# A change to a kernel

A Trainium2 kernel in raw Bass. Each change is traced through the code before it is run; then its result is given, and at the end why.

## The inputs

From the reference program:

~~~python
D_MODEL = 1024
BATCH = 1
SEQ = 256
DEPTH = 2
DEC_BATCH = 8
DEC_SEQ = 4
PAST_LEN = 256
PAGE_SIZE = 128
N_HEADS = 8
HEAD_DIM = D_MODEL // N_HEADS
IDX_HEADS = 8
IDX_DIM = 64
IDX_TOPK = 256
IDX_QBLOCK = 64
ATTN_SCALE = HEAD_DIM ** -0.5
ATTN_SPLITS = (N_HEADS * HEAD_DIM,
               2 * N_HEADS * HEAD_DIM,
               3 * N_HEADS * HEAD_DIM,
               3 * N_HEADS * HEAD_DIM + IDX_HEADS * IDX_DIM,
               3 * N_HEADS * HEAD_DIM + IDX_HEADS * IDX_DIM + IDX_DIM)
ATTN_IN = 3 * N_HEADS * HEAD_DIM + IDX_HEADS * IDX_DIM + IDX_DIM + IDX_HEADS
GM_CHUNK = 128
GM_WIDTH = D_MODEL
GM_GROUPS = 8
GM_GROUP_DIM = GM_WIDTH // GM_GROUPS
D_FF = 2816
N_EXPERTS = 8
TOP_K_EXPERTS = 2
D_FF_EXPERT = 3584
N_ATTN_LAYERS = (DEPTH + 1) // 2
N_GMLP_LAYERS = DEPTH // 2
EPS = 1e-6
NEG = -1e30
kernel_name = 'dsa_gmlp_hybrid_step'
~~~

The reference program's inputs, by name, type and shape:

~~~text
x_prompt: float32 [1, 256, 1024]
x_sample: float32 [8, 4, 1024]
cache_k: float32 [1, 20, 128, 8, 128]
cache_v: float32 [1, 20, 128, 8, 128]
cache_kidx: float32 [1, 20, 128, 64]
page_table: int32 [8, 2]
norm_mix: float32 [2, 1024]
norm_ffn: float32 [2, 1024]
attn_w_in: float32 [1, 1024, 3656]
attn_g_q: float32 [1, 128]
attn_g_k: float32 [1, 128]
attn_g_kidx: float32 [1, 64]
attn_w_out: float32 [1, 1024, 1024]
gm_w_in: float32 [1, 1024, 2048]
gm_ln_g: float32 [1, 1024]
gm_ln_b: float32 [1, 1024]
gm_w_s: float32 [1, 8, 128, 128]
gm_b_s: float32 [1, 8, 128]
gm_w_out: float32 [1, 1024, 1024]
ffn_w_gate: float32 [1, 1024, 2816]
ffn_w_up: float32 [1, 1024, 2816]
ffn_w_down: float32 [1, 2816, 1024]
moe_w_router: float32 [1, 1024, 8]
moe_w_gate: float32 [1, 8, 1024, 3584]
moe_w_up: float32 [1, 8, 1024, 3584]
moe_w_down: float32 [1, 8, 3584, 1024]
~~~

## The kernel

This version passes the check below. Parts that the changes do not touch are left out, as marked.

~~~python
import itertools
from contextlib import ExitStack
import concourse.bass as bass
from concourse import mybir
from concourse.alu_op_type import AluOpType as ALU
F32 = mybir.dt.float32
F32R = mybir.dt.float32r
I32 = mybir.dt.int32
ACT = mybir.ActivationFunctionType
AX = mybir.AxisListType
P = 128
D = 1024
# ... lines 13 to 15 left out
NS = NSEQ * TS
T = NP + NS
ROWS = [P, P, NS]
H, HD = 8, 128
# ... lines 20 to 26 left out
E = 8
CH = 512
NCH = DFE // CH
SLOT = KD * CH
RING = 7
# ... lines 32 to 36 left out
MAXBLK = (T + P - 1) // P
ITEMS = E * MAXBLK
# ... lines 39 to 43 left out
GATE, UP, DOWN = range(3)
# ... lines 45 to 54 left out
U0 = 2 * RING
class Bank:
    def __init__(self, banks, full, freed):
        self.banks, self.full_sem, self.freed_sem = banks, full, freed
# ... lines 59 to 62 left out
    def ap(self, name):
        return self.banks[self.index[name] % len(self.banks)]
    def full(self, name):
        return self.full_sem, self.index[name] + 1
    def freed(self, name):
        n = self.index[name]
        who = self.order[n]
        return self.freed_sem[who], self.order[:n + 1].count(who)
# ... lines 71 to 77 left out
def build(nc, a, out):
    ctx = ExitStack()
    def sem(name):
        return ctx.enter_context(nc.semaphore(name))
    def sb(name, shape, dt=F32, stack=None):
        return (stack or ctx).enter_context(nc.sbuf_tensor(name, shape, dt))
    def both(name, shape, stack=None):
        with ExitStack() as under:
            bits12 = sb(name + "_r", shape, F32R, stack=under)
        return sb(name, shape, stack=stack), bits12
# ... lines 88 to 101 left out
    iota = sb("iota", [P, P])
# ... lines 103 to 192 left out
    moe = ExitStack()
    wqh = sb("wqh", [P, NH, HALF], F32R, stack=moe)
    assert NH * HALF >= 2 * KD * T + 1024
    htok = sb("htok", [P, 5, D], F32R, stack=moe)
    sel = sb("sel", [P, 3, E], stack=moe)
    slot_of = sb("slot_of", [P, 3, ITEMS + 1], stack=moe)
    comb = sb("comb", [P, 3, ITEMS + 1], stack=moe)
    cnt_i = sb("cnt_i", [1, 1], I32, stack=moe)
    pick = sb("pick", [P, 3, P], F32R, stack=moe)
# ... lines 202 to 208 stand in the diff
    lg = sb("lg", [P, 3, 2 * E], stack=route)
    wk = sb("wk", [P, 3, 2 * E], stack=route)
    r8 = sb("r8", [P, 3, 8], stack=route)
    l8 = sb("l8", [P, 3, 8], stack=route)
    ex = sb("ex", [P, 3, E], stack=route)
    cden = sb("cden", [P, 3, 4], stack=route)
    pos = sb("pos", [P, 3, E], stack=route)
    cnt = sb("cnt", [P, 8], stack=route)
    route.close()
    heTl = sb("heTl", [P, CH], F32R, stack=moe)
    he = sb("he", [P, CH], stack=moe)
    xtok = sb("xtok", [P, 3, D], stack=moe)
    router_only = ExitStack()
    uT = sb("uT", [P, KD, T], stack=router_only)
    squares = sb("squares", [P, 3, CH], stack=router_only)
    wr = sb("wr", [P, KD, E], stack=router_only)
    wrg = sb("wrg", [P, KD, E], stack=router_only)
# ... lines 226 to 234 stand in the diff
    A = Bank(banks[0:6], a_full, {"act": a_act, "dve": a_dve})
    B = Bank(banks[6:8], b_full, {"act": b_act, "dve": b_dve})
    w_in = [sem(f"w_in{i}") for i in range(RING)]
    x_in = [sem(f"x_in{i}") for i in range(3)]
    par_in, pt_in, kip_in, gm_in, wr_in, ws_in = (sem(n) for n in
        ("par_in", "pt_in", "kip_in", "gm_in", "wr_in", "ws_in"))
    const, zeros, chain, achain, pchain = (sem(n) for n in ("const", "zeros", "chain", "achain", "pchain"))
    sq_act, sq_dve, root, h_ready = (sem(n) for n in ("sq_act", "sq_dve", "root", "h_ready"))
    par_ok, kisq_ok, kiroot, kiT_ok, kip2_ok, kieps_ok = (sem(n) for n in ("par_ok", "kisq_ok", "kiroot", "kiT_ok", "kip2_ok", "kieps_ok"))
    hg_ready = sem("hg_ready")
    score_ok, masked, smask_ok, selw_ok = (sem(n) for n in ("score_ok", "masked", "smask_ok", "selw_ok"))
    qsq, qroot, qk_ok = (sem(n) for n in ("qsq", "qroot", "qk_ok"))
    neg_ok, exp_ok, p_ok = (sem(n) for n in ("neg_ok", "exp_ok", "p_ok"))
    kt_free, part_used = sem("kt_free"), sem("part_used")
    v_head, v_tail, v_used, o_used = (sem(n) for n in ("v_head", "v_tail", "v_used", "o_used"))
    pair_ok, stat_zero, stat_head = (sem(n) for n in ("pair_ok", "stat_zero", "stat_head"))
    stored, kv_stored = sem("stored"), sem("kv_stored")
    ln_ok, lnroot, ws_ok, wsS_ok = (sem(n) for n in ("ln_ok", "lnroot", "ws_ok", "wsS_ok"))
    mk_ok, mix_ok, ln_bad = (sem(n) for n in ("mk_ok", "mix_ok", "ln_bad"))
    moe_zero, neg_m1, ex_ok, sel_ok, items_ok = (sem(n) for n in ("moe_zero", "neg_m1", "ex_ok", "sel_ok", "items_ok"))
    d_head, d_tail, p_tail, d_used = (sem(n) for n in ("d_head", "d_tail", "p_tail", "d_used"))
    h_head, h_tail, hh_head, hh_tail = (sem(n) for n in ("h_head", "h_tail", "hh_head", "hh_tail"))
    q_head, q_tail, q_used = sem("q_head"), sem("q_tail"), sem("q_used")
    usq_ok, usum_ok, r_ok, rk_ok, silu_ok, prod_ok, gelu_ok = (sem(n) for n in
        ("usq_ok", "usum_ok", "r_ok", "rk_ok", "silu_ok", "prod_ok", "gelu_ok"))
    late_ok = sem("late_ok")
    ss_zero, ss_ok, ssum_ok, rroot, uT_ok, wrg_ok = (sem(n) for n in
# ... lines 262 to 267 stand in the diff
    SCORES = {3 + g: g for g in range(6)}
    NU = 6
    unit_tile = [0, 0, 1, 1, 1, 1]
# ... lines 271 to 296 left out
    for half in range(2):
# ... lines 298 to 300 left out
        for half in range(2):
# ... lines 302 to 337 left out
    for half in range(2):
# ... lines 339 to 358 left out
        for half in range(2):
# ... lines 360 to 381 left out
        last = min(4 * i + 3, NFB - 1)
        stream += [(("fg", i), A.full(("fg", last))), (("fu", i), A.full(("fu", last)))]
    for half in range(2):
        for part in range(3):
# ... lines 386 to 400 left out
    for half in range(2):
# ... lines 402 to 405 left out
    for half in range(2):
        for part in range(3):
            quarters += [(("fd", half, part), "rows", q) for q in range(min(8, NFB - 8 * part) // 2)]
    for half in range(2):
# ... lines 410 to 432 left out
    def of_pair(g, pg, e, part, bank=None):
# ... lines 434 to 447 left out
    def token_rows(m, low):
        if m < 2:
            return htok[:, 2 * low + m, :]
        return htok[NS * low:NS * low + NS, 4, :]
    def half_of(g, h, ring=ring):
        return ring[expert_slot(g)][:, HALF * h:HALF * h + HALF]
    def place(kind, c, h=1):
# ... lines 455 to 467 stand in the diff
    assert PER_ITEM % RING == 0 and HI % NH == 0
    x_prompt, x_sample = a["x_prompt"][0], a["x_sample"].rearrange("b t d -> (b t) d")
# ... lines 470 to 485 left out
    def _(sp):
        sp.dma_start(pt_i[0:1, :], a["page_table"].rearrange("(o b) n -> o (b n)", o=1)).then_inc(pt_in, 16)
        for m in range(1, 3):
            src = x_prompt[P * m:P * m + P, :] if m < 2 else x_sample
            sp.dma_start(xin[0:ROWS[m], m, :], src).then_inc(x_in[m], 16)
        for n, (name, _) in enumerate(stream):
# ... lines 492 to 505 left out
            if name == ("vp", 3):
                for group, pair, rows in (("v", o_v, tok), ("kt", o_k, ktok)):
                    for half in range(2):
                        sp.wait_ge(*A.freed((group, 2, half)))
                    for m in range(3):
                        sp.dma_start(rows_of(pair, m), rows[0:ROWS[m], m, :]).then_inc(kv_stored, 16)
# ... lines 512 to 522 left out
            elif name[0] in ("kp", "vp"):
                for j in range(2 * PAGES):
                    pg = sp.value_load(pt_i[0:1, 4 * name[1] + j:4 * name[1] + j + 1], min_val=0, max_val=n_pool - 1)
                    src = cache[name[0]][bass.ds(pg, 1), :, :].rearrange("o s c -> (o s) c")
                    sp.dma_start(ring[s][:, D * j:D * j + D], src).then_inc(got, 16)
# ... lines 528 to 555 left out
        for g, (kind, c) in enumerate(PRO + BODY):
            if g < RING:
                sp.wait_ge(*stream[N0 + g - RING][1])
            else:
                sp.wait_ge(q_tail, U0 + 2 * (g - RING + 1))
            expert_tile(c // NCH, g, kind, c % NCH)
        sp.wait_ge(items_ok, 1)
        last_item = sp.value_load(cnt_i[0:1, 0:1], min_val=E - 1, max_val=ITEMS - 1)
        def expert_body(i, tiles):
            for t, (kind, c) in enumerate(tiles):
                g = len(PRO) + t
                sp.wait_ge(q_tail, i * HI + (U0 + 2 * (g - RING + 1)))
# ... lines 568 to 572 left out
    def _(pool):
        done = [0]
        def link(ins):
            done[0] += 1
            ins.then_inc(pchain, 1)
            pool.wait_ge(pchain, done[0])
# ... lines 579 to 582 left out
        def select(t, op, fill, base, pattern, cm):
            return nc.gpsimd.affine_select(out=t, in_=t, compare_op=op, fill=fill, base=base, pattern=pattern,
                                           channel_multiplier=cm)
# ... lines 586 to 604 left out
        nc.gpsimd.iota(iota[:], [[1, P]], base=0, channel_multiplier=0,
                       allow_small_or_imprecise_dtypes=True).then_inc(const, 1)
        memsets((pair_sel[:], 0.0))
        for part in range(2):
# ... lines 609 to 631 left out
        nc.gpsimd.memset(big_r[:, 2 * CH:6 * CH].bitcast(F32), 0.0).then_inc(stat_zero, 1)
        pool.wait_ge(*A.freed(("wst", 1)))
        select(wsT[:], ALU.is_ge, 0.0, 0, [[0, 8], [1, P]], -1).then_inc(ws_ok, 1)
# ... lines 635 to 640 stand in the diff
        last = nc.gpsimd.memset(htok[2 * NS:P, 4, :].bitcast(F32), 0.0)
        last.then_inc(moe_zero, 1)
        pool.wait_ge(items_ok, 1)
        for m in range(3):
            r = ROWS[m]
            for blk in range(1, MAXBLK):
# ... lines 647 to 655 stand in the diff
        done = [0]
        def link(ins):
            done[0] += 1
            ins.then_inc(achain, 1)
            act.wait_ge(achain, done[0])
        def copy(dst, src):
            return nc.scalar.activation(dst, src, ACT.Copy)
        def store(dst, src):
            nonlocal N_STORED
            N_STORED += 1
            act.dma_start(dst, src).then_inc(stored, 16)
        split = [0]
        def heads_before(stop):
            while split[0] < stop:
# ... lines 670 to 674 left out
                copy(its_heads(n), in_tile(n)).then_inc(d_head, 1)
                split[0] += 1
        def h_heads(ready, seen, src=hL):
# ... lines 678 to 684 stand in the diff
        act.dma_start(small[32:33, :], a["attn_g_q"]).then_inc(par_in, 16)
        act.dma_start(small[33:34, :], a["attn_g_k"]).then_inc(par_in, 16)
        act.dma_start(small[34:35, 0:ID], a["attn_g_kidx"]).then_inc(par_in, 16)
        act.dma_start(small[34:35, ID:P], a["attn_g_kidx"]).then_inc(par_in, 16)
        def raw_heads(n, name, chunks, dst):
            for m in chunks:
                act.wait_ge(*A.freed((name, m)))
                nc.scalar.activation(dst[:, m, :], xT[:, m, :], ACT.Copy, scale=gT[:, 8 * n + m:8 * n + m + 1])\
# ... lines 693 to 721 left out
        nc.scalar.activation(rt[:], B.ap("kissq")[:, 0:T], ACT.Sqrt, scale=1.0 / P).then_inc(b_act, 1)
        heads_before(3)
        for q in range(4):
            act.wait_ge(*A.full(("kipt", q)))
            copy(kipT[:, 4 * q:4 * q + 4, :], A.ap(("kipt", q))[:].rearrange("p (a s) -> p a s", a=4)).then_inc(a_act, 1)
        def take_indexer(n):
            if n == 0:
# ... lines 729 to 731 left out
                copy(kitok[0:NS, 2, :], kio[0:NS, 2, 0:ID]).then_inc(a_act, 1)
# ... lines 733 to 736 left out
            elif n in SCORES:
# ... lines 738 to 740 left out
                nc.scalar.activation(rl[:, g, :], A.ap(("is", g))[:], ACT.Relu, scale=ID ** -0.5).then_inc(a_act, 1)
        for n in range(17):
# ... lines 743 to 748 left out
            if n >= 1:
# ... lines 750 to 753 left out
                nc.scalar.activation(rt2[:, j % 2, :], B.ap(("qkn", j))[:, 0:T], ACT.Sqrt, bias=epst[:, 0:1],
                                     scale=1.0 / HD).then_inc(b_act, 1)
# ... lines 756 to 762 left out
        for m in range(3):
            act.wait_ge(*A.full(("v", m, 0)))
            copy(tok[0:ROWS[m], m, 0:CH], A.ap(("v", m, 0))[0:ROWS[m], :]).then_inc(a_act, 1)
        for m in range(3):
            act.wait_ge(*A.full(("kt", m, 0)))
            copy(ktok[0:ROWS[m], m, 0:CH], A.ap(("kt", m, 0))[0:ROWS[m], :]).then_inc(a_act, 1)
# ... lines 769 to 775 left out
        def take_kt(n):
# ... lines 777 to 779 left out
            copy(KT[:, n % 2, 0:4, :], A.ap(("ktr", n, 0))[:].rearrange("p (h s) -> p h s", h=4)).then_inc(a_act, 1)
        def value_head(n):
# ... lines 782 to 784 left out
            copy(value_heads(n), value_page(n)).then_inc(v_head, 1)
        def take_pair(i):
# ... lines 787 to 789 left out
            copy(so_sb[:, i % 2, 0:CH], A.ap(("ov", i, 0))[:]).then_inc(a_act, 1)
        take_kt(0)
        value_head(0)
        for b in range(NSEQ):
# ... lines 794 to 796 left out
            if 1 <= b <= NU:
# ... lines 798 to 801 left out
                copy(PT[:, u % 2, :], A.ap(("pt", u))[:]).then_inc(a_act, 1)
# ... lines 803 to 814 left out
        copy(stS, B.ap("st")[:]).then_inc(b_act, 1)
        act.wait_ge(*B.full("stn"))
        copy(stN, B.ap("stn")[0:NS, 0:H * NS]).then_inc(b_act, 1)
# ... lines 818 to 837 left out
        def hidden_head(f):
            act.wait_ge(prod_ok, f + 1)
            copy(hh[:, f, :], hhl[:, f, :]).then_inc(hh_head, 1)
# ... lines 841 to 865 left out
        act.dma_start(lng[:], a["gm_ln_g"][0:1, :].broadcast_to([P, D])).then_inc(gm_in, 16)
        act.dma_start(lnb[:], a["gm_ln_b"][0:1, :].broadcast_to([P, D])).then_inc(gm_in, 16)
# ... lines 868 to 873 left out
        nc.scalar.activation(rk[0:NS, 2:3], sums[0:NS, T + 2 * E:T + 2 * E + 1], ACT.Sqrt, bias=epst[0:NS, 0:1],
                             scale=1.0 / D)
        nc.scalar.activation(rt[:], sums[:, 0:T], ACT.Sqrt, bias=epst[:, 0:1], scale=1.0 / D).then_inc(b_act, 1)
        for half in range(2):
            heads_before(GV0 + QU * half + QU + WD)
            for m in range(3):
# ... lines 880 to 882 left out
                nc.scalar.activation(gv[0:r, m, CH * half:CH * half + CH], A.ap(("gv", m, half))[0:r, :], ACT.Gelu,
                                     scale=rk[0:r, m:m + 1]).then_inc(a_act, 1)
        for q in range(2):
            act.wait_ge(*A.full(("wst", q)))
            copy(wsT[:, 4 * q:4 * q + 4, :], A.ap(("wst", q))[:].rearrange("p (g i) -> p g i", g=4)).then_inc(a_act, 1)
# ... lines 888 to 902 left out
        def take_xtok(m, half):
            r = ROWS[m]
            copy(xtok[0:r, m, CH * half:CH * half + CH], A.ap(("xo", m, half))[0:r, :]).then_inc(a_act, 1)
        nc.scalar.activation(rtok[0:1, 3:4], epst[0:1, 0:1], ACT.Sqrt)
        act.wait_ge(ss_zero, 1)
        for m in range(KD):
            heads_before(min(GO0 + m + 1 + WD, GO0 + KD))
            act.wait_ge(*A.freed(("go", m)))
            nc.scalar.activation(uT[:, m, :], xT[:, m, :], ACT.Copy, scale=gT[:, 24 + m:25 + m]).then_inc(uT_ok, 1)
            if m == 5:
                for t in range(3):
                    act.wait_ge(*A.full(("xo", t, 0)))
                    half_squares(t, 0)
                    take_xtok(t, 0)
        for t in range(3):
            act.wait_ge(*A.full(("xo", t, 1)))
            half_squares(t, 1)
        act.wait_ge(ssum_ok, 1)
        nc.scalar.activation(rtok[:, 0:3], ss[:, 0, 0:3], ACT.Sqrt, bias=epst[:, 0:1], scale=1.0 / D).then_inc(rroot, 1)
# ... lines 922 to 925 left out
        for m in range(3):
            for half in range(2):
                act.wait_ge(*A.full(("ho", m, half)))
                r = ROWS[m]
                nc.scalar.activation(token_rows(m, 0)[:, CH * half:CH * half + CH], A.ap(("ho", m, half))[0:r, :], ACT.Copy,
                                     scale=rtok[0:r, m:m + 1]).then_inc(hoh_ok, 1)
        GA_BANK = [banks[7], banks[1]]
        def take_rows(n, bank, half):
            act.wait_ge(ro_full, n)
            copy(xgr[:, CH * half:CH * half + CH], bank[:]).then_inc(xgr_ok, 1)
        def take_gathered(bank, half):
            return copy(xgh[:, 4 * half:4 * half + 4, :], bank[:].rearrange("p (k s) -> p k s", k=4)).then_inc(xgh_ok, 1)
        def head(i, n):
            if n % 2 == 0:
                act.wait_ge(*arrival(i, n // 2))
            if n >= NH:
                act.wait_ge(q_used, i * HI + (U0 + n - NH + 1))
            copy(hi_buf(n), half_of(n // 2, n % 2)).then_inc(q_head, 1)
        def silu(i, c):
            nc.scalar.activation(he[:], banks[c % NCH % 2][:], ACT.Silu).then_inc(sg_ok, 1)
        def take_heT(i, c):
            act.wait_ge(t_full, i * NCH + (c + 1))
            copy(heTh[:], banks[6][:]).then_inc(heTh_ok, 1)
# ... lines 949 to 952 left out
        for half in range(2):
            take_rows(half + 1, banks[6 + half], half)
        for half in range(2):
            act.wait_ge(ga_full, half + 1)
            take_gathered(banks[6 + half], half)
        for m in range(3):
            act.wait_ge(neg_m1, m + 1)
            nc.scalar.activation(ex[0:ROWS[m], m, :], lg[0:ROWS[m], m, 0:E], ACT.Exp,
                                 bias=cden[0:ROWS[m], m, 0:1]).then_inc(ex_ok, 1)
        for n in range(NH, HPRO + 3):
            head(0, n)
            if n == HPRO:
                act.wait_ge(q_used, U0 + 2)
                silu(0, 0)
        act.wait_ge(items_ok, 1)
        last_item = act.value_load(cnt_i[0:1, 0:1], min_val=E - 1, max_val=ITEMS - 1)
        def act_body(i, tiles):
            halves = 2 * len(tiles)
            last = tiles is LAST
            for p in range(3, halves if last else halves + 3):
                head(i, HPRO + p)
                kind, c = BODY[p // 2 % PER_ITEM]
                if p < halves and tiles[p // 2][0] == DOWN and (p % 2 == 0 or tiles[p // 2] == LAST[-1] and last):
                    c = tiles[p // 2][1]
                    if c < NCH - 1 or not last or p % 2:
                        take_heT(i, c)
# ... lines 979 to 1005 stand in the diff
    def _(dve):
        v = nc.vector
        done = [0]
        def link(ins):
            done[0] += 1
            ins.then_inc(chain, 1)
            dve.wait_ge(chain, done[0])
        split, turned = [F0], [KD]
        def tails_before(stop):
            while split[0] < stop:
                n = split[0]
                dve.wait_ge(d_head, n + 1)
                v.tensor_tensor(in_tile(n, ring_r), in_tile(n), its_heads(n).bitcast(F32), ALU.subtract)\
                 .then_inc(d_tail, 1)
                split[0] += 1
        def h_tail_of(c):
            turned[0] += 1
            dve.wait_ge(h_head, turned[0])
            v.tensor_tensor(hL_r[:, c, :], hL[:, c, :], hT_r[:, c, :].bitcast(F32), ALU.subtract).then_inc(h_tail, 1)
        def raw_tail(n, m, heads):
            turned[0] += 1
            dve.wait_ge(h_head, turned[0])
            v.scalar_tensor_tensor(out=hL_r[:, m, :], in0=xT[:, m, :], scalar=gT[:, 8 * n + m:8 * n + m + 1],
                                   in1=heads[:, m, :].bitcast(F32), op0=ALU.mult, op1=ALU.subtract).then_inc(h_tail, 1)
            k = KD * (n - 1) + m
            dve.wait_ge(usq_ok, k + 1)
            if m == 0:
                v.tensor_copy(rt[:], usq[:, 0, :]).then_inc(usum_ok, 1)
# ... lines 1034 to 1040 stand in the diff
            dve.wait_ge(*A.full(("xt", c)))
            if c == 0:
                dve.wait_ge(*A.freed("par"))
            v.tensor_scalar(hE[:, c, :], A.ap(("xt", c))[:, 0:T], gT[:, c:c + 1], None, ALU.mult).then_inc(hg_ready, 1)
# ... lines 1045 to 1048 left out
        link(v.tensor_scalar(madd_t[:], vmask[:], 1.0, -NEG, ALU.subtract, ALU.mult))
# ... lines 1050 to 1068 left out
        for c in range(KD):
            v.tensor_tensor(hN[:, c, :], hE[:, c, :], rt[:], ALU.mult).then_inc(h_ready, 1)
# ... lines 1071 to 1073 left out
        v.scalar_tensor_tensor(out=kiT[:], in0=A.ap("ki")[:, 0:T], scalar=gT[:, 34:35], in1=rt[:],
                               op0=ALU.mult, op1=ALU.mult).then_inc(a_dve, 1)
        dve.wait_ge(*A.full("wi"))
        v.tensor_scalar(wi[:], A.ap("wi")[:, 0:2 * IH].rearrange("p (m h) -> p m h", m=2), IH ** -0.5, None, ALU.mult)
        v.tensor_scalar(wiT[:], A.ap("wi")[0:IH, 64:64 + NS], IH ** -0.5, None, ALU.mult).then_inc(a_dve, 1)
        dve.wait_ge(*A.freed("wi"))
        for c in range(KD):
            dve.wait_ge(h_head, c + 1)
            v.tensor_tensor(hE_r[:, c, :], hN[:, c, :], hT_r[:, c, :].bitcast(F32), ALU.subtract).then_inc(h_tail, 1)
        dve.wait_ge(*A.full("wrep"))
        v.tensor_tensor(selw[:, 0, :], selm[:, 0, :], A.ap("wrep")[:, 0:NS], ALU.mult)
        v.tensor_tensor(selw[:, 1, :], selm[:, 1, :], A.ap("wrep")[:, 0:NS], ALU.mult).then_inc(a_dve, 1)
# ... lines 1086 to 1112 left out
        def rounds():
# ... lines 1114 to 1126 left out
            v.tensor_scalar(sc0[:], sc0[:], MARKED, NEG, ALU.is_gt, ALU.mult).then_inc(smask_ok, 1)
            v.tensor_scalar(sc1[:], sc1[:], MARKED, NEG, ALU.is_gt, ALU.mult).then_inc(smask_ok, 1)
# ... lines 1129 to 1138 left out
        for n in range(16):
            dve.wait_ge(*B.freed(("qkn", n)))
            link(v.reciprocal(rt2[:, n % 2, :], rt2[:, n % 2, :]))
            dst, g = (qT, 32) if n < 8 else (kT, 33)
            v.scalar_tensor_tensor(out=dst[:, n % 8, :], in0=A.ap(("qk", n))[:, 0:T], scalar=gT[:, g:g + 1],
                                   in1=rt2[:, n % 2, :], op0=ALU.mult, op1=ALU.mult).then_inc(a_dve, 1)
# ... lines 1145 to 1150 left out
        for name, dst in (("v", tok), ("kt", ktok)):
            for m in range(3):
                r = ROWS[m]
                dve.wait_ge(*A.full((name, m, 1)))
                v.tensor_copy(dst[0:r, m, CH:D], A.ap((name, m, 1))[0:r, :]).then_inc(a_dve, 1)
# ... lines 1156 to 1167 left out
        def softmax_out(u, rows, nh, w, half):
            dve.wait_ge(exp_ok, u + 1)
            link(v.reciprocal(st[0:rows, 2 * (u % 2) + 1, 4:4 + nh], st[0:rows, 2 * (u % 2) + 1, 0:nh]))
            v.tensor_tensor(half, half, st[0:rows, 2 * (u % 2) + 1, 4:4 + nh].unsqueeze(2).broadcast_to([rows, nh, w]),
                            ALU.mult).then_inc(p_ok, 1)
# ... lines 1173 to 1260 left out
        for half in range(2):
# ... lines 1262 to 1275 left out
        v.tensor_tensor(wrg[:], wr[:], gT[:, 24:32].unsqueeze(2).broadcast_to([P, KD, E]), ALU.mult).then_inc(wrg_ok, 1)
# ... lines 1277 to 1300 left out
        for c in range(KD):
            dve.wait_ge(*A.full(("gu", c)))
            v.tensor_tensor(gu[:, c, :], A.ap(("gu", c))[:, 0:T], rt[:], ALU.mult).then_inc(a_dve, 1)
# ... lines 1304 to 1318 left out
        for g in range(8):
# ... lines 1320 to 1329 left out
            v.tensor_tensor(hL[:, g, :], hL[:, g, :], gu[:, g, :], ALU.mult).then_inc(mix_ok, 1)
# ... lines 1331 to 1337 left out
        v.tensor_copy(lgT[:], B.ap("rtT")[0:E, 0:T]).then_inc(b_dve, 1)
# ... lines 1339 to 1350 left out
        for m in range(3):
            r = ROWS[m]
            link(v.max(r8[0:r, m, :], lg[0:r, m, 0:E]))
            v.tensor_scalar(cden[0:r, m, 0:1], r8[0:r, m, 0:1], -1.0, None, ALU.mult).then_inc(neg_m1, 1)
# ... lines 1355 to 1361 left out
        for m in range(3):
            for half in range(2):
                r, part = ROWS[m], slice(CH * half, CH * half + CH)
                dve.wait_ge(hoh_ok, 2 * m + half + 1)
                v.scalar_tensor_tensor(out=token_rows(m, 1)[:, part], in0=A.ap(("ho", m, half))[0:r, :],
                                       scalar=rtok[0:r, m:m + 1], in1=token_rows(m, 0)[:, part].bitcast(F32),
                                       op0=ALU.mult, op1=ALU.subtract).then_inc(a_dve, 1)
# ... lines 1369 to 1382 left out
        v.tensor_copy(pos[0:NS, 2, :], A.ap("pos")[0:NS, 2 * E:3 * E]).then_inc(a_dve, 1)
        dve.wait_ge(*A.freed("pos"))
        for m in range(3):
# ... lines 1386 to 1388 left out
            link(v.tensor_scalar(slot_of[0:r, m, 0:E], pos[0:r, m, :], -FAR, None, ALU.add))
        link(v.tensor_copy(slot_of[NS:2 * NS, 2, 0:E], slot_of[0:NS, 2, 0:E]))
        def picks(item):
            for m in range(3):
                r = P
                last = v.tensor_scalar(pick[0:r, m, :], iota[0:r, :], slot_of[0:r, m, bass.ds(item, 1)], None,
                                       ALU.is_equal)
            return last
        picks(0).then_inc(pick_ok, 1)
        link(v.tensor_reduce(r8[0:1, 0, 0:1], cnt[0:1, 0:E], AX.X, ALU.max))
        link(v.tensor_scalar(r8[0:1, 0, 1:2], r8[0:1, 0, 0:1], float(P), float(E), ALU.is_gt, ALU.mult))
        link(v.tensor_scalar(r8[0:1, 0, 2:3], r8[0:1, 0, 0:1], float(2 * P), float(E), ALU.is_gt, ALU.mult))
        link(v.tensor_tensor(r8[0:1, 0, 3:4], r8[0:1, 0, 1:2], r8[0:1, 0, 2:3], ALU.add))
# ... lines 1402 to 1410 stand in the diff
        def tail(i, n):
            dve.wait_ge(q_head, i * HI + (n + 1))
            minus(lo_buf(n), half_of(n // 2, n % 2), hi_buf(n)).then_inc(q_tail, 1)
        def gathered_tails(bank, half, n):
            dve.wait_ge(xgh_ok, n)
            part = slice(4 * half, 4 * half + 4)
            minus(xgl[:, part, :], bank[:].rearrange("p (k s) -> p k s", k=4), xgh[:, part, :]).then_inc(xg_ok, 1)
        def hidden(i, c):
            dve.wait_ge(sg_ok, i * NCH + (c + 1))
            v.tensor_tensor(he[:], he[:], banks[2 + c % NCH % 2][:], ALU.mult).then_inc(he_ok, 1)
        def heT_tails(i, c):
            dve.wait_ge(heTh_ok, i * NCH + (c + 1))
            minus(heTl[:], banks[6][:], heTh[:]).then_inc(heT_ok, 1)
        tail(0, 0)
        for half in range(2):
# ... lines 1426 to 1431 left out
        dve.wait_ge(q_used, U0 + HPRO)
        hidden(0, 0)
        def dve_body(i, tiles):
            halves = 2 * len(tiles)
            last = tiles is LAST
            for p in range(3, halves if last else halves + 3):
                tail(i, HPRO + p)
                if p < halves and tiles[p // 2][0] == DOWN:
                    c = tiles[p // 2][1]
                    if p % 2 == (1 if last and c == NCH - 1 else 0):
                        heT_tails(i, c)
# ... lines 1443 to 1464 stand in the diff
    def _(pe):
        mm = nc.tensor.matmul
        tr = nc.tensor.transpose
        def weights(name):
            pe.wait_ge(*arrived_at[name])
        def sum_of_squares(n):
# ... lines 1471 to 1473 left out
            last = mm(bank[:, 0:T], ones[:], rt[:], start=True, stop=True)
# ... lines 1475 to 1515 left out
        def project_tokens_split(name, half, n0, tails, seen=None):
# ... lines 1517 to 1546 left out
        for p in range(4):
            project(("qi", p), w3("qi"), P * p, (hg_ready, 1) if p == 0 else None, hE)
            if p == 1:
                B.room(pe, ("ssq", 0))
                pe.wait_ge(sq_dve, 1)
                mm(B.ap(("ssq", 0))[:, 0:T], ones[:], hT[:, 0, :], start=True, stop=True).then_inc(b_full, 1)
# ... lines 1553 to 1568 left out
        mm(B.ap("kissq")[:, 0:T], ones[:], kisq[:], start=False, stop=True).then_inc(b_full, 1)
# ... lines 1570 to 1579 left out
        mm(A.ap("wrep")[:, 0:NS], rep8[:], wiT[:], start=True, stop=True).then_inc(a_full, 1)
# ... lines 1581 to 1629 left out
        for half in range(2):
# ... lines 1631 to 1760 left out
        for half in range(2):
# ... lines 1762 to 1781 left out
        for half in range(2):
# ... lines 1783 to 1791 left out
        for c in range(KD):
            project_split(("gu", c), GU0 + c, hL_r)
            if c == 1:
                A.room(pe, "wsr")
                pe.wait_ge(ws_ok, 1)
                mm(A.ap("wsr")[0:NS, 0:8 * TS], rep4[:], wsT[0:TS, :, 0:TS], start=True, stop=True).then_inc(a_full, 1)
# ... lines 1798 to 1848 left out
        for m in range(4):
            r = ROWS[m] if m < 3 else P
            parts = list(range(min(m, 2) + 1)) if m < 3 else [0, 1, 2]
            for k in parts:
                kr = ROWS[k]
                left = upper[0:kr, 0:r] if k == m else ones[0:kr, 0:r]
                last = mm(A.ap("pos")[0:r, E * m:E * m + E], left, sel[0:kr, k, :], start=(k == 0), stop=(k == parts[-1]))
        last.then_inc(a_full, 1)
        def gather_rows(half, bank):
            part = slice(CH * half, CH * half + CH)
            for m in range(2):
                for low in range(2):
# ... lines 1861 to 1868 stand in the diff
            last.then_inc(ga_full, 1)
        def scatter(k, bank):
            m, half = k // 2, k % 2
# ... lines 1872 to 1877 stand in the diff
            w_h, w_l = hi_buf(n), lo_buf(n)
            if kind != DOWN:
                bank = banks[2 * kind + c % NCH % 2][:]
                for j in range(4):
                    k, part = 4 * h + j, slice(CH * j, CH * j + CH)
                    mm(bank, xgh[:, k, :], w_h[:, part], start=(k == 0), stop=False)
                    mm(bank, xgh[:, k, :], w_l[:, part], start=False, stop=False)
                    last = mm(bank, xgl[:, k, :], w_h[:, part], start=False, stop=(k == KD - 1))
            else:
                for j in range(2):
                    left = slice(P * (2 * h + j), P * (2 * h + j) + P)
# ... lines 1889 to 1895 left out
            last.then_inc(q_used, 1)
        def turn(i, c):
            pe.wait_ge(he_ok, i * NCH + (c + 1))
            for j in range(4):
                last = tr(banks[6][:, P * j:P * j + P], he[:, P * j:P * j + P], ident[:])
# ... lines 1901 to 1903 left out
        spare(A.ap("spare"), pickT[:, 0:P], ysbh[:, 0:CH], 14)
        pe.wait_ge(*A.freed(("ho", 2, 1)))
        pe.wait_ge(pick_ok, 1)
        pe.wait_ge(*B.freed("rt"))
# ... lines 1908 to 1914 stand in the diff
        for n in range(HPRO):
            half_tile(0, n, *PRO[n // 2])
        pe.wait_ge(items_ok, 1)
        last_item = pe.value_load(cnt_i[0:1, 0:1], min_val=E - 1, max_val=ITEMS - 1)
        def pe_body(i, tiles):
            last = tiles is LAST
            for p in range(2 * len(tiles)):
                kind, c = tiles[p // 2]
                if p % 2 == 0:
                    if kind == GATE:
# ... lines 1925 to 1928 left out
                            pe.wait_ge(sg_ok, i * NCH + max(c - 1, 1))
                    elif kind == UP or c == NCH - 1 and last:
                        turn(i, c - 1 if kind == UP else c)
# ... lines 1932 to 1969 stand in the diff
END_BANK = [0, 1, 2, 3, 6, 7]
INS = ["x_prompt", "x_sample", "cache_k", "cache_v", "cache_kidx", "page_table", "norm_mix", "norm_ffn",
       "attn_w_in", "attn_g_q", "attn_g_k", "attn_g_kidx", "attn_w_out", "gm_w_in", "gm_ln_g", "gm_ln_b",
       "gm_w_s", "gm_b_s", "gm_w_out", "ffn_w_gate", "ffn_w_up", "ffn_w_down", "moe_w_router", "moe_w_gate",
       "moe_w_up", "moe_w_down"]
OUTS = {
    "y_prompt": (1, NP, D), "y_sample": (NSEQ, TS, D),
    "k_prompt": (1, NP // P, P, H, HD), "v_prompt": (1, NP // P, P, H, HD), "kidx_prompt": (1, NP // P, P, ID),
    "k_sample": (1, NSEQ, TS, H, HD), "v_sample": (1, NSEQ, TS, H, HD), "kidx_sample": (1, NSEQ, TS, ID),
    "gm_v_sample": (1, NSEQ, TS, D),
# ... lines 1980 to 1997 left out
~~~

## The check

Each version is built for the chip and then run in the instruction-level simulator with its race detector on. The run must end, and the outputs must be finite and agree with the reference within bounds. A version can fail by a data race, a semaphore race, a deadlock, NaN or inf, wrong values, a read of memory that it has not written, or a refusal by the build. The simulator fills memory that was never written with NaN and refuses most reads of bytes that still belong to an earlier tile.

## Change 1, to the kernel above

~~~diff
--- before.py
+++ after.py
@@ -202,7 +202,7 @@
     pickT = sb("pickT", [P, 3 * P], F32R, stack=moe)
     xgh = sb("xgh", [P, KD, P], F32R, stack=moe)
     xgl = sb("xgl", [P, KD, P], F32R, stack=moe)
-    ysbh = sb("ysbh", [P, D], F32R, stack=moe)
+    ysb, ysbh = both("ysbh", [P, D], moe)
     xgr, ysbl = both("ysbl", [P, D], moe)
     heTh = sb("heTh", [P, CH], F32R, stack=moe)
     route = ExitStack()
@@ -226,9 +226,18 @@
     lgT = sb("lgT", [E, T], stack=router_only)
     router_only.close()
     wql = sb("wql", [P, NH, HALF], F32R, stack=moe)
+    wcol = sb("wcol", [P, 3, 4], F32R, stack=moe)
+    ids = sb("ids", [P, 4], stack=moe)
+    dump = sb("dump", [P, 1], stack=moe)
+    miss = sb("miss", [P, 2], stack=moe)
+    w_slot = sb("w_slot", [P, 2], stack=moe)
+    idx_from = sb("idx_from", [P, 1], I32, stack=moe)
+    idx_to = sb("idx_to", [P, 1], I32, stack=moe)
     ss = sb("ss", [P, 2, 4], stack=moe)
     rtok = sb("rtok", [P, 4], stack=moe)
     moe.close()
+    x_rows = nc.dram_tensor("x_rows", [T + P, D], F32).ap()
+    z_rows = nc.dram_tensor("z_rows", [T + P, D], F32).ap()
     banks = [ctx.enter_context(nc.psum_tensor(f"bank{i}", [P, 512], F32)) for i in range(8)]
     a_full, a_act, a_dve = sem("a_full"), sem("a_act"), sem("a_dve")
     b_full, b_act, b_dve = sem("b_full"), sem("b_act"), sem("b_dve")
@@ -262,6 +271,10 @@
         ("ss_zero", "ss_ok", "ssum_ok", "rroot", "uT_ok", "wrg_ok"))
     t_full, pg_full, ga_full, sc_full = (sem(n) for n in ("t_full", "pg_full", "ga_full", "sc_full"))
     ro_full, xgr_ok = sem("ro_full"), sem("xgr_ok")
+    wcol_zero, wcol_ok, ix_full, to_ok, from_ok, w_ok, y_out = (sem(n) for n in
+        ("wcol_zero", "wcol_ok", "ix_full", "to_ok", "from_ok", "w_ok", "y_out"))
+    x_set, z_set, xg_in, z_in, xtok_in = (sem(n) for n in ("x_set", "z_set", "xg_in", "z_in", "xtok_in"))
+    gathers, scatters = sem("gathers"), sem("scatters")
     heTh_ok, xgh_ok, hoh_ok, yh_ok = (sem(n) for n in ("heTh_ok", "xgh_ok", "hoh_ok", "yh_ok"))
     sg_ok, he_ok, heT_ok, xg_ok, pickT_ok, y_ok, pick_ok, sc_ok = (sem(n) for n in
         ("sg_ok", "he_ok", "heT_ok", "xg_ok", "pickT_ok", "y_ok", "pick_ok", "sc_ok"))
@@ -455,13 +468,12 @@
         return 2 * BODY.index((kind, c)) + h
     def after_half(i, p):
         return q_used, i * HI + (U0 + HPRO + p + 1)
-    SCAT = {place(DOWN, 0) + 2 * k: k for k in range(6)}
+    SLOTS_OF = place(DOWN, 0)
+    NEXT_OF = place(DOWN, 1)
     TURN_PICK = place(DOWN, 2)
-    ROWS_OF = {place(GATE, 5): 0, place(UP, 5): 1}
-    TAKE_ROWS = {place(DOWN, 4): 0, place(GATE, 6): 1}
     TURN_ROWS = {place(DOWN, 4): 0, place(GATE, 6): 1}
     TAKE = {place(DOWN, 5): 0, place(GATE, NCH, 0): 1}
-    BASE = {q_used: U0, q_tail: U0, pickT_ok: 1, y_ok: 1, sc_ok: 6}
+    BASE = {q_used: U0, q_tail: U0, y_out: 2}
     def start_counters(engine, *sems):
         for s in sems:
             engine.sem_inc(s, BASE[s])
@@ -635,6 +647,9 @@
         nc.gpsimd.memset(ss[:], 0.0).then_inc(ss_zero, 1)
         pool.wait_ge(stored, 16 * 4)
         pool.wait_ge(*A.freed(("go", KD - 1)))
+        nc.gpsimd.iota(ids[:, 0:3], [[P, 3]], base=1, channel_multiplier=1, allow_small_or_imprecise_dtypes=True)
+        nc.gpsimd.iota(dump[:], [[1, 1]], base=T + 1, channel_multiplier=1, allow_small_or_imprecise_dtypes=True)
+        nc.gpsimd.memset(wcol[:].bitcast(F32), 0.0)
         for t, v in ((slot_of, -FAR), (comb, 0.0), (lg, MARK), (l8, MARK), (pickT, 0.0), (ysbh, 0.0)):
             last = nc.gpsimd.memset(t[:] if t.dtype == F32 else t[:].bitcast(F32), v)
         link(last)
@@ -647,9 +662,41 @@
                 last = nc.gpsimd.tensor_scalar(slot_of[0:r, m, E * blk:E * blk + E], pos[0:r, m, :], -FAR - P * blk, None, ALU.add)
         link(last)
         nc.gpsimd.tensor_copy(slot_of[NS:2 * NS, 2, E:ITEMS], slot_of[0:NS, 2, E:ITEMS]).then_inc(late_ok, 1)
-        pool.wait_ge(late_ok, 1)
-        pool.wait_ge(ga_full, 2)
-        nc.gpsimd.memset(ysbl[:].bitcast(F32), 0.0).then_inc(y_ok, 1)
+        pool.wait_ge(hoh_ok, 6)
+        for m in range(3):
+            pool.dma_start(x_rows[P * m:P * m + ROWS[m], :], token_rows(m, 0).bitcast(F32)).then_inc(x_set, 16)
+        pool.dma_start(x_rows[T:T + P, :], token_rows(0, 0).bitcast(F32)).then_inc(xg_in, 16)
+        pool.wait_ge(*A.freed(("ho", 2, 1)))
+        pool.wait_ge(x_set, 16 * 3)
+        for m in range(3):
+            pool.dma_start(x_rows[P * m:P * m + ROWS[m], :], token_rows(m, 1).bitcast(F32), accum_op=ALU.add)\
+                .then_inc(x_set, 16)
+        pool.wait_ge(*A.freed(("xo", 2, 1)))
+        for m in range(3):
+            pool.dma_start(z_rows[P * m:P * m + ROWS[m], :], xtok[0:ROWS[m], m, :]).then_inc(z_set, 16)
+        pool.dma_start(z_rows[T:T + P, :], xtok[:, 0, :]).then_inc(z_in, 16)
+        pool.wait_ge(x_set, 16 * 6)
+        pool.wait_ge(xg_in, 16)
+        pool.wait_ge(z_set, 16 * 3)
+        pool.wait_ge(z_in, 16)
+        pool.wait_ge(items_ok, 1)
+        last_item = pool.value_load(cnt_i[0:1, 0:1], min_val=E - 1, max_val=ITEMS - 1)
+        with pool.Fori(0, last_item) as i:
+            pool.wait_ge(from_ok, i + 1)
+            pool.wait_ge(ga_full, i * 2 + 2)
+            pool.sem_inc(gathers, 1)
+            pool.indirect_dma_start(out=xgr[:], out_offset=None, in_=x_rows,
+                                    in_offset=bass.IndirectOffsetOnAxis(ap=idx_from[:, 0:1], axis=0)).then_inc(xg_in, 16)
+            pool.wait_ge(to_ok, i + 1)
+            pool.wait_ge(y_out, i * 2 + 4)
+            pool.wait_ge(z_in, i * 16 + 16)
+            pool.sem_inc(scatters, 1)
+            pool.indirect_dma_start(out=z_rows, out_offset=bass.IndirectOffsetOnAxis(ap=idx_to[:, 0:1], axis=0),
+                                    in_=ysb[:], in_offset=None, compute_op=ALU.add).then_inc(z_in, 16)
+        pool.wait_ge(z_in, last_item * 16 + 16)
+        pool.sem_inc(scatters, 1)
+        for m in range(3):
+            pool.dma_start(xtok[0:ROWS[m], m, :], z_rows[P * m:P * m + ROWS[m], :]).then_inc(xtok_in, 16)
     @block.scalar
     def _(act):
         nonlocal N_STORED
@@ -678,7 +725,7 @@
             for c in range(KD):
                 act.wait_ge(ready, seen + c + 1)
                 copy(hT_r[:, c, :], src[:, c, :]).then_inc(h_head, 1)
-        start_counters(act, pickT_ok)
+        start_counters(act, y_out)
         act.dma_start(xin[:, 0, :], x_prompt[0:P, :]).then_inc(x_in[0], 16)
         for r, w in enumerate((a["norm_mix"][0], a["norm_ffn"][0], a["norm_mix"][1], a["norm_ffn"][1])):
             act.dma_start(small[8 * r:8 * r + 8, :], w.rearrange("(c p) -> c p", p=P)).then_inc(par_in, 16)
@@ -979,27 +1026,30 @@
                     if c < NCH - 1 or not last:
                         act.wait_ge(*after_half(i, place(GATE, c + 1)))
                         silu(i, c + 1)
-                if p == TURN_PICK + 2:
-                    act.wait_ge(pg_full, i + 1)
-                    act.wait_ge(sc_full, i * 6 + 6)
+                if p == TURN_PICK + 2 and last:
+                    act.wait_ge(pg_full, 1)
                     copy(pickT[:, 0:T], banks[7][:, 0:T]).then_inc(pickT_ok, 1)
-                if p in TAKE_ROWS and not last:
-                    half = TAKE_ROWS[p]
-                    take_rows(i * 2 + (half + 3), GA_BANK[half], half)
                 if p in TAKE and not last:
                     half = TAKE[p]
                     act.wait_ge(*after_half(i, place(UP, NCH - 1, half)))
                     act.wait_ge(ga_full, i * 2 + (half + 3))
                     take_gathered(GA_BANK[half], half)
             act.wait_ge(*after_half(i, halves - 1))
-            act.wait_ge(sc_full, i * 6 + 6)
+            act.wait_ge(z_in, i * 16 + 16)
+            if not last:
+                act.wait_ge(w_ok, i + 1)
             for half in range(2):
-                copy(ysbh[:, CH * half:CH * half + CH], banks[4 + half][:]).then_inc(yh_ok, 1)
+                part = slice(CH * half, CH * half + CH)
+                if last:
+                    copy(ysbh[:, part], banks[4 + half][:]).then_inc(yh_ok, 1)
+                else:
+                    nc.scalar.activation(ysb[:, part], banks[4 + half][:], ACT.Copy, scale=w_slot[:, 0:1])\
+                        .then_inc(y_out, 1)
         with act.Fori(0, last_item) as i:
             act_body(i, BODY)
         act_body(last_item, LAST)
         for m in range(3):
-            act.wait_ge(sc_ok, last_item * 6 + (2 * m + 14))
+            act.wait_ge(sc_ok, 2 * m + 2)
             store(rows_of(o_y, m), xtok[0:ROWS[m], m, :])
         act.wait_ge(stored, 16 * N_STORED)
     @block.vector
@@ -1034,7 +1084,7 @@
             else:
                 dve.wait_ge(usum_ok, k)
                 v.tensor_tensor(rt[:], rt[:], usq[:, m % 2, :], ALU.add).then_inc(usum_ok, 1)
-        start_counters(dve, sc_ok, y_ok, q_tail)
+        start_counters(dve, q_tail)
         dve.wait_ge(*A.full("par"))
         v.tensor_copy(gT[:], A.ap("par")[:, 0:35]).then_inc(a_dve, 1)
         for c in range(KD):
@@ -1402,9 +1452,19 @@
         v.tensor_scalar(cnt_i[0:1, 0:1], r8[0:1, 0, 3:4], float(E - 1), None, ALU.add).then_inc(items_ok, 1)
         dve.wait_ge(items_ok, 1)
         last_item = dve.value_load(cnt_i[0:1, 0:1], min_val=E - 1, max_val=ITEMS - 1)
+        def weights_of(item):
+            w = comb[:, :, bass.ds(item + 1, 1)]
+            link(v.tensor_copy(wcol[:, :, 1:2], w))
+            v.tensor_tensor(wcol[:, :, 2:3], w, wcol[:, :, 1:2].bitcast(F32), ALU.subtract).then_inc(wcol_ok, 1)
+        def row_numbers(dst, c):
+            link(v.scalar_tensor_tensor(out=miss[:, 0:1], in0=banks[7][:, c:c + 1], scalar=0.0, in1=dump[:, 0:1],
+                                        op0=ALU.is_equal, op1=ALU.mult))
+            link(v.scalar_tensor_tensor(out=miss[:, 1:2], in0=banks[7][:, c:c + 1], scalar=-1.0, in1=miss[:, 0:1],
+                                        op0=ALU.add, op1=ALU.add))
+            return v.tensor_copy(dst[:, 0:1], miss[:, 1:2])
         def add_back(i, k, bank):
             m, half = k // 2, k % 2
-            dve.wait_ge(sc_full, i * 6 + (k + 1))
+            dve.wait_ge(sc_full, k + 1)
             x = xtok[0:ROWS[m], m, CH * half:CH * half + CH]
             v.scalar_tensor_tensor(out=x, in0=bank[0:ROWS[m], :], scalar=comb[0:ROWS[m], m, bass.ds(i, 1)],
                                    in1=x, op0=ALU.mult, op1=ALU.add).then_inc(sc_ok, 1)
@@ -1443,22 +1503,34 @@
                 if p % 6 == 0 and p >= 6:
                     dve.wait_ge(*after_half(i, place(UP, p // 6)))
                     hidden(i, p // 6)
-                if p - 2 in SCAT:
-                    add_back(i, SCAT[p - 2], banks[7])
-                if p == TURN_PICK + 3 and not last:
-                    dve.wait_ge(pg_full, i + 1)
+                if p == SLOTS_OF + 2 and not last:
+                    dve.wait_ge(ix_full, i * 2 + 1)
+                    dve.wait_ge(z_in, i * 16 + 16)
+                    row_numbers(idx_to, 0).then_inc(to_ok, 1)
+                    dve.wait_ge(y_out, i * 2 + 2)
+                    v.tensor_scalar(w_slot[:, 0:1], banks[7][:, 1:2], banks[7][:, 2:3], None, ALU.add)\
+                        .then_inc(w_ok, 1)
                     picks(i + 1).then_inc(pick_ok, 1)
+                if p == NEXT_OF + 2 and not last:
+                    dve.wait_ge(ix_full, i * 2 + 2)
+                    dve.wait_ge(xg_in, i * 16 + 16)
+                    row_numbers(idx_from, 4).then_inc(from_ok, 1)
+                    weights_of(i + 1)
                 if p in TAKE and not last:
                     gathered_tails(GA_BANK[TAKE[p]], TAKE[p], i * 2 + (TAKE[p] + 3))
-            for half in range(2):
+            for half in range(2 if last else 0):
                 part = slice(CH * half, CH * half + CH)
-                dve.wait_ge(yh_ok, i * 2 + (half + 1))
+                dve.wait_ge(yh_ok, half + 1)
                 minus(ysbl[:, part], banks[4 + half][:], ysbh[:, part]).then_inc(y_ok, 1)
         GA_BANK = [banks[7], banks[1]]
+        v.tensor_copy(wcol[:, 0:2, 0:1].rearrange("p m c -> p (m c)"), ids[:, 0:2])
+        v.tensor_copy(wcol[0:NS, 2, 0:1], ids[0:NS, 2:3])
+        weights_of(0)
         dve.wait_ge(late_ok, 1)
         with dve.Fori(0, last_item) as i:
             dve_body(i, BODY)
         dve_body(last_item, LAST)
+        dve.wait_ge(xtok_in, 16 * 3)
         for k in range(6):
             add_back(last_item + 1, k, banks[END_BANK[k]])
     @block.tensor
@@ -1861,8 +1933,7 @@
                     mm(bank[:], pick[:, m, :], token_rows(m, low)[:, part], start=(m == 0 and low == 0), stop=False)
             last = mm(bank[:], pick[:, 2, :], htok[:, 4, part], start=False, stop=True)
             last.then_inc(ro_full, 1)
-        def turn_rows(n, half, bank):
-            pe.wait_ge(xgr_ok, n)
+        def turn_rows(half, bank):
             for j in range(4):
                 c = 4 * half + j
                 last = tr(bank[:, P * j:P * j + P], xgr[:, P * c:P * c + P], ident[:])
@@ -1872,6 +1943,10 @@
             part, left = slice(CH * half, CH * half + CH), pickT[:, P * m:P * m + P]
             mm(bank[:], left, ysbh[:, part], start=True, stop=False)
             mm(bank[:], left, ysbl[:, part], start=False, stop=True).then_inc(sc_full, 1)
+        def numbers(c):
+            for m in range(3):
+                last = mm(banks[7][:, c:c + 4], pick[:, m, :], wcol[:, m, :], start=(m == 0), stop=(m == 2))
+            last.then_inc(ix_full, 1)
         def half_tile(i, n, kind, c):
             h = n % 2
             pe.wait_ge(q_tail, i * HI + (U0 + n + 1))
@@ -1908,7 +1983,8 @@
         for half in range(2):
             gather_rows(half, banks[6 + half])
         for half in range(2):
-            turn_rows(half + 1, half, banks[6 + half])
+            pe.wait_ge(xgr_ok, half + 1)
+            turn_rows(half, banks[6 + half])
         spare(A.ap("spare"), pickT[:, 0:P], ysbh[:, 0:CH], 5)
         pe.wait_ge(*A.freed("pos"))
         pe.wait_ge(xg_ok, 2)
@@ -1932,38 +2008,34 @@
                     if kind == DOWN:
                         pe.wait_ge(heT_ok, i * NCH + (c + 1))
                         if c == 0:
-                            pe.wait_ge(y_ok, i * 2 + 2)
+                            pe.wait_ge(y_out, i * 2 + 2)
                 elif kind == GATE and c == NCH:
                     pe.wait_ge(xg_ok, i * 2 + 4)
                 half_tile(i, HPRO + p, kind, c)
-                if p in SCAT:
-                    k = SCAT[p]
-                    if k == 0:
-                        pe.wait_ge(pickT_ok, i + 1)
-                    pe.wait_ge(sc_ok, i * 6 + (k + 6))
-                    scatter(k, banks[7])
-                if p == TURN_PICK:
-                    pe.wait_ge(sc_ok, i * 6 + 12)
+                if p == SLOTS_OF and not last:
+                    pe.wait_ge(wcol_ok, i + 1)
+                    pe.wait_ge(pick_ok, i + 1)
+                    numbers(0)
+                if p == NEXT_OF and not last:
+                    pe.wait_ge(pick_ok, i + 2)
+                    numbers(4)
+                if p == TURN_PICK and last:
                     for m in range(3):
                         r = ROWS[m]
                         piece = tr(banks[7][:, P * m:P * m + r], pick[0:r, m, :].bitcast(F32), ident[0:r, 0:r])
                     piece.then_inc(pg_full, 1)
-                if p in ROWS_OF and not last:
-                    half = ROWS_OF[p]
+                if p in TURN_ROWS and not last:
+                    half = TURN_ROWS[p]
                     if half == 0:
-                        pe.wait_ge(pick_ok, i + 2)
-                        pe.wait_ge(pickT_ok, i + 2)
+                        pe.wait_ge(xg_in, i * 16 + 32)
                     else:
                         pe.wait_ge(sg_ok, i * NCH + 6)
-                    gather_rows(half, (banks[7], banks[1])[half])
-                if p in TURN_ROWS and not last:
-                    half = TURN_ROWS[p]
-                    turn_rows(i * 2 + (half + 3), half, (banks[7], banks[1])[half])
+                    turn_rows(half, (banks[7], banks[1])[half])
         with pe.Fori(0, last_item) as i:
             pe_body(i, BODY)
         pe_body(last_item, LAST)
-        pe.wait_ge(y_ok, last_item * 2 + 4)
-        pe.wait_ge(pickT_ok, last_item + 2)
+        pe.wait_ge(y_ok, 2)
+        pe.wait_ge(pickT_ok, 1)
         for k in range(6):
             scatter(k, banks[END_BANK[k]])
     return ctx
~~~

### Trace

1. Hunks in order.
 - `ysb, ysbh = both(...)`: an F32 and an F32R name over one buffer.
 - After `wql` come `wcol`, `ids`, `dump`, `miss`, `w_slot`, `idx_from`, `idx_to`. `ss` and `rtok` shift. DRAM gains `x_rows` and `z_rows`, each [T+P, D].
 - Fourteen semaphores are added.
 - `SCAT`, `ROWS_OF` and `TAKE_ROWS` give way to `SLOTS_OF` and `NEXT_OF`. `BASE` keeps `q_used`, `q_tail` and `y_out: 2`.
 - Pool: iotas, a `wcol` memset, DRAM copies, a loop of one gather and one scatter-add per item, and a reload of `xtok`. The `ysbl` memset goes.
 - Scalar: weighted copies into `ysb`; `pickT` only in the last body.
 - Vector: `weights_of`, `row_numbers`, `w_slot`; `add_back` only at the end.
 - PE: `numbers` into bank 7; `turn_rows` waits on `xg_in`; scatters only at the end.

2. Shapes. T = 256 + 32 = 288 and ROWS = 128, 128, 32. `ids` is 1 + 128m + p, and `dump` is T + 1 + p. For an occupied slot the number is n+1; `miss[:,0]` is 0 and the result is n. For an empty slot the number is 0; the result is T+1+p-1 = T+p, at most 415, inside 416 rows. Indices within one scatter are unique, as the Trainium skill's DMA page demands of an accumulating scatter, because a token has one slot per item and dump rows differ by p.

3. Can the duplicated `slot_of[NS:2 * NS, 2]` rows double the token number? `pick` has ones there too. `wcol` is zeroed and only `wcol[0:NS, 2, 0:1]` gets ids, so the number counts once. The weight uses `comb` rows 32 to 63 at m=2, memset to 0.0; the printed code writes nothing else there, though some `comb` writers are left out. Integers up to 288 are small, and the weight is split into a head and a remainder, summed in `w_slot`.

4. Weight column: `add_back(last_item + 1, ...)` uses column item+1, and `weights_of(item)` reads `item + 1`. They agree.

5. Position numbers. `place` defaults to h=1. The spacing implied by `p % 6 == 0` with `place(UP, p // 6)` puts DOWN 0 at p=5, DOWN 1 at 11, DOWN 2 at 17, DOWN 4 at 29, GATE 6 at 31 and DOWN 5 at 35. Vector acts at 7 and 13.

6. Bank 7, i=0. Initial transposes are read by Scalar and Vector, closed by `pe.wait_ge(xg_ok, 2)`. At p=5 `numbers(0)` waits `wcol_ok` 1 and `pick_ok` 1, then raises `ix_full` to 1. Vector reads columns 0, 1 and 2, then `picks(1)` raises `pick_ok` to 2. PE's `numbers(4)` waits for 2, so no read overlaps its write. `ix_full` 2 releases Vector, whose `row_numbers(idx_from, 4)` reads column 4 and raises `from_ok` to 1. PE next writes bank 7 at p=29 after `xg_in` 32, which follows `from_ok`. The readers of that transpose are closed by `xg_ok` 2i+4 before the next item. Item 3 repeats this with `ix_full` 7 and 8, and `xg_in` 80.

7. Bank 1 at GATE 6: the `gather_rows` that preceded it is gone, but `sg_ok` i*7+6 stays and is `silu(i, 5)`, the last reader of bank 1. That hazard closes.

8. `xgr`: gather i waits `ga_full` 2i+2, which is the previous item's second transpose half. PE waits `xg_in` 16i+32: the initial 16, plus 16 for each of gathers 0 to i. Gather i+1 needs `ga_full` 2i+4, so no other increment meets that wait. `idx_from` is rewritten after `xg_in` 16i+16, meaning gather i-1 is complete.

9. `ysb` and `z_in`: z_in is 16 after the initial dump copy, and scatter i makes it 16i+32. Scalar overwrites `ysb` for item i after 16i+16, thus after scatter i-1. Scatter i waits `y_out` 2i+4, with base 2 plus two per item. `idx_to` is rewritten after the same 16i+16. `w_slot` is rewritten after `y_out` 2i+2. PE's first DOWN waits `y_out` 2i+2, so banks 4 and 5 are free.

10. Is there a cycle? Gather i needs Vector p=13 of item i, and scatter i-1 issued earlier. Scatter i-1 needs Scalar's end of item i-1, which needs PE half 41 of item i-1 and `w_ok` from p=7 of i-1. Vector at p=7 of item i waits for `ix_full` 2i+1 and scatter i-1, while PE at p=5 needs only tails already made. PE p=29 waits for gather i. Every arrow points back.

11. DRAM. Head rows of `x_rows` are copied after `hoh_ok` 6. Tail rows accumulate after `A.freed(("ho", 2, 1))` and `x_set` 48, as the skill asks of an accumulating DMA (wait for the earlier DMA's semaphore). Gathers begin after `x_set` 96, `xg_in` 16, `z_set` 48 and `z_in` 16. Dump rows hold finite data; their weight is 0, so zero lands in dump rows. The accumulate is on Pool, the required queue. `z_rows` copies follow `A.freed(("xo", 2, 1))`; who frees the second halves stands in left-out lines. First halves are copied by Scalar before its `hoh_ok` work.

12. Last body. Does PE still hold a `pick_ok` wait for the transposes? `picks(last_item)` was awaited as `i + 2` at p=11 of the preceding iteration. `pg_full` 1, `pickT_ok` 1, `yh_ok` 1 and 2, `y_ok` 2, and `sc_full`/`sc_ok` 1 to 6 all start from 0, matching the shrunken `BASE`. `ysbh` is written after `z_in` last_item*16+16, so all scatters are done. `ysbl` shares `xgr`, whose last PE read precedes. The removed memset has no other purpose in the printed lines, since `minus` fills `ysbl` before the scatters. `xtok` is reloaded after all scatters, and Vector waits `xtok_in` 48.

13. Legality. `w_slot` takes a PSUM tensor and a PSUM pointer scalar; the skill does not count pointer scalars toward the one PSUM input. `row_numbers` has one PSUM input. Both `scale` and immediates are plain. `wcol[:, 0:2, 0:1].rearrange("p m c -> p (m c)")` merges a stride of 4 with a size-1 dim; its element list is well defined, and whether the builder accepts it is not shown.

14. First writes. `wcol`, `ids` and `dump` are written before `link(last)` and `moe_zero`. `miss` and `w_slot` are written before being read. `ss` shifts by about a hundred to a few hundred bytes, and its memset precedes the `stored` wait. Which older buffer lies there is in left-out lines. The added space is small and the total cannot be formed.

15. Weighing. No fault follows from printed lines. The riskiest access is the scatter-add from `ysb` into `z_rows` against Scalar's next `ysb` write and the following scatter, closed by `act.wait_ge(z_in, i * 16 + 16)` and `pool.wait_ge(z_in, i * 16 + 16)`. Residual risk sits in the shifted `ss` and the builder's view of the rearrange. The forecast is a pass.

Verdict before the run: it passes the check (chance of passing: 75 in 100).

### Result

The version failed with a data race.

~~~text
RaceCondition: Single-core race (core 0)
READ(miss) without proper synchronization with prior op WRITE(miss) which is DVE instruction #719, but this READ is only synchronized with DVE instructions through #715.
Prior Instruction I-4315 : DVE TensorScalarPtr wait:S[z_in]>=R[DVE_tmp_4312] out=[dt.float32@miss_set:[[2, 128], [1, 1]]] in=[dt.float32@bank7_set:[[512, 128], [1, 1]], 0, dt.float32@dump_set:[[1, 128], [1, 1]]] op0=AluOpType.is_equal reverse0=False op1=AluOpType.mult reverse1=False apply_transpose=False is_tensor_scalar_addr=False is_scalar_tensor_tensor=True is_tensor_tensor_scan=False negate_second_output=False  update:S[chain]++1
Current Instruction I-4317 : DVE TensorScalarPtr wait:S[chain]>=152 out=[dt.float32@miss_set+1:[[2, 128], [1, 1]]] in=[dt.float32@bank7_set:[[512, 128], [1, 1]], -1, dt.float32@miss_set:[[2, 128], [1, 1]]] op0=AluOpType.add reverse0=False op1=AluOpType.add reverse1=False apply_transpose=False is_tensor_scalar_addr=False is_scalar_tensor_tensor=True is_tensor_tensor_scan=False negate_second_output=False  update:S[chain]++1
~~~

## Trying a fix

In `row_numbers`, I-4315 writes `miss[:, 0:1]` and raises `chain`; I-4317 reads it behind `chain>=152`. The detector finds the read synchronized with DVE instructions only through #715, not #719. `link` bakes the Python count `done[0]` into its wait, but the new calls stand inside `dve.Fori`, which is traced once. Each turn adds five increments: two per `row_numbers` and one in `weights_of`. At turn i the first write brings `chain` to 152 + 5i, so from the second turn on `chain>=152` is already met. The change set this off by putting `link` in the loop body. A repair can add 5i to all five waits. `weights_of` has the same slip on `wcol[:, :, 1:2]`; its call before the loop needs no offset. The printed Pool and Scalar loops call no `link`.

~~~diff
--- before.py
+++ after.py
@@ -1057,8 +1057,8 @@
         v = nc.vector
         done = [0]
-        def link(ins):
+        def link(ins, before=0):
             done[0] += 1
             ins.then_inc(chain, 1)
-            dve.wait_ge(chain, done[0])
+            dve.wait_ge(chain, before + done[0])
         split, turned = [F0], [KD]
         def tails_before(stop):
@@ -1453,13 +1453,14 @@
         dve.wait_ge(items_ok, 1)
         last_item = dve.value_load(cnt_i[0:1, 0:1], min_val=E - 1, max_val=ITEMS - 1)
-        def weights_of(item):
+        LINKS = 5
+        def weights_of(item, before=0):
             w = comb[:, :, bass.ds(item + 1, 1)]
-            link(v.tensor_copy(wcol[:, :, 1:2], w))
+            link(v.tensor_copy(wcol[:, :, 1:2], w), before)
             v.tensor_tensor(wcol[:, :, 2:3], w, wcol[:, :, 1:2].bitcast(F32), ALU.subtract).then_inc(wcol_ok, 1)
-        def row_numbers(dst, c):
+        def row_numbers(dst, c, before):
             link(v.scalar_tensor_tensor(out=miss[:, 0:1], in0=banks[7][:, c:c + 1], scalar=0.0, in1=dump[:, 0:1],
-                                        op0=ALU.is_equal, op1=ALU.mult))
+                                        op0=ALU.is_equal, op1=ALU.mult), before)
             link(v.scalar_tensor_tensor(out=miss[:, 1:2], in0=banks[7][:, c:c + 1], scalar=-1.0, in1=miss[:, 0:1],
-                                        op0=ALU.add, op1=ALU.add))
+                                        op0=ALU.add, op1=ALU.add), before)
             return v.tensor_copy(dst[:, 0:1], miss[:, 1:2])
         def add_back(i, k, bank):
@@ -1507,5 +1508,5 @@
                     dve.wait_ge(ix_full, i * 2 + 1)
                     dve.wait_ge(z_in, i * 16 + 16)
-                    row_numbers(idx_to, 0).then_inc(to_ok, 1)
+                    row_numbers(idx_to, 0, i * LINKS).then_inc(to_ok, 1)
                     dve.wait_ge(y_out, i * 2 + 2)
                     v.tensor_scalar(w_slot[:, 0:1], banks[7][:, 1:2], banks[7][:, 2:3], None, ALU.add)\
@@ -1515,6 +1516,6 @@
                     dve.wait_ge(ix_full, i * 2 + 2)
                     dve.wait_ge(xg_in, i * 16 + 16)
-                    row_numbers(idx_from, 4).then_inc(from_ok, 1)
-                    weights_of(i + 1)
+                    row_numbers(idx_from, 4, i * LINKS).then_inc(from_ok, 1)
+                    weights_of(i + 1, i * LINKS)
                 if p in TAKE and not last:
                     gathered_tails(GA_BANK[TAKE[p]], TAKE[p], i * 2 + (TAKE[p] + 3))
@@ -1528,6 +1529,8 @@
         weights_of(0)
         dve.wait_ge(late_ok, 1)
+        linked = done[0]
         with dve.Fori(0, last_item) as i:
             dve_body(i, BODY)
+        assert done[0] - linked == LINKS
         dve_body(last_item, LAST)
         dve.wait_ge(xtok_in, 16 * 3)
~~~

Each of the five waits now asks for the count that its own instruction brings, in every turn, so both `miss` reads, the copy into the index and the `wcol` subtraction are ordered. The assertion pins the five. No space is added. The new counts need five more register-held waits, in the form that `i * HI` already uses. A fault in later turns, hidden until now, is the main risk; the handshakes of `z_in`, `xg_in`, `y_out` and `ix_full` recount cleanly. Chance of passing: 77 in 100.

The patched version passed the check.

The run bears out the cause: with 5i added, the waits order the `miss` and `wcol` pairs on every turn that was simulated. The patched version was not run on a chip. The patch cures the fault and gives up no part of the change and no overlap that the change intended. The printed code shows no other `link` in a hardware loop; those in Python loops are unrolled. The hunk for `weights_of` was not run alone, but the same count shows that its old wait is met too early from the second turn on. The assertion only checks the number five while the kernel is built, and orders nothing.

## Why change 1 failed

A wait inside a hardware loop for an increment made in the same trip, on a semaphore that is never lowered, must ask for a count that grows with the trip, because the body is traced once while its semaphore keeps rising. Before the change the printed `link` calls on Vector stood in straight-line code, where a Python count is exact.

A chip is exposed too. The Trainium skill's VectorE page says the DRAIN does not make a same-engine read-after-write safe, and that a just-written value was measured stale. A stale `miss` could give wrong row indices.

The trace in hindsight. No step looked at `link` inside the loop. Step 14 closed `miss` with "`miss` and `w_slot` are written before being read", which is program order only. Step 6 followed bank 7 through the trip i=0 and said that "Item 3 repeats this" for `ix_full` and `xg_in`, but never carried `chain` into a second trip.

The printed code allowed the check: the wait in `link` has no term in `i`, while the hand-written loop waits do, such as `i * 16 + 16` and `i * 2 + 1`.

Step 15's "No fault follows from printed lines" is therefore false. Step 10's "PE at p=5 needs only tails already made" is incomplete as well: PE there also waits for `wcol_ok` i+1 and `pick_ok` i+1. Both are raised before Vector's p=7 of item i, so no cycle follows. The rearrange doubted in steps 13 and 15 was no build refusal: the run reached the race detector, and the patched version keeps that line and passes.

To carry over. When a change calls a chaining helper from a hardware loop body, check whether its wait value grows with the loop index, by as many as one trip adds to the semaphore. A constant threshold on a semaphore that keeps rising orders the body's own increments only in the first trip; for an increment made before the loop it is enough.
